# A change to a kernel

A Trainium2 kernel in raw Bass. Each change is traced through the code before it is run; then its result is given, and at the end why.

## The inputs

From the reference program:

~~~python
D_MODEL = 1024
BATCH = 1
SEQ = 256
DEPTH = 1
SSD_EXPAND = 2
D_INNER = SSD_EXPAND * D_MODEL
SSD_HEAD_DIM = 64
SSD_HEADS = D_INNER // SSD_HEAD_DIM
SSD_GROUPS = 8
SSD_STATE = 128
SSD_CONV = 5
SSD_CHUNK = 128
CONV_DIM = D_INNER + 2 * SSD_GROUPS * SSD_STATE
ATTN_HEAD_DIM = 64
ATTN_Q_HEADS = D_MODEL // ATTN_HEAD_DIM
ATTN_KV_HEADS = 4
ATTN_WIDTH = ATTN_Q_HEADS * ATTN_HEAD_DIM
KV_WIDTH = ATTN_KV_HEADS * ATTN_HEAD_DIM
WINDOW = 128
BLOCK = 128
N_BUCKETS = 32
MAX_DISTANCE = 128
D_FF = 4 * D_MODEL
EPS = 1e-6
IN_SPLITS = (D_INNER, CONV_DIM, 2 * SSD_HEADS, ATTN_WIDTH, KV_WIDTH, KV_WIDTH, 2 * D_MODEL)
N_IN = sum(IN_SPLITS)
GRID_W = 64
N_HEADS = 8
HEAD_DIM = 64
ATTN_WIDTH_2 = N_HEADS * HEAD_DIM
CONV_WIDTH = D_MODEL // 2
CONV_K = 3
WIN_ROWS_MAX = 8
WIN_COLS = 16
Q_COL_BLOCK = 16
KEY_COL_SPAN = 32
D_FF_2 = 4 * D_MODEL
NEG_INF = -1e30
PROJ_SPLITS = [ATTN_WIDTH_2, ATTN_WIDTH_2, ATTN_WIDTH_2, CONV_WIDTH, CONV_WIDTH, CONV_WIDTH, D_MODEL]
def setup_inputs(seed=0):
    out = dict(first_inputs(seed))
    for name, value in second_inputs(seed + 1).items():
        if name != "x":
            out[name + "_2"] = value
    return out
def setup_inputs(seed=0):
    import zlib
    import numpy as np
    out = dict(_drawn_inputs(seed))
    spreads = {}
    factors = {'attn_sink': 8.0,
     'norm1_g_2': 4.884,
     'q_norm_g_2': 64.0,
     'k_norm_g_2': 64.0,
     'norm2_g_2': 35.408,
     'rpb_2': 8.0}
    for name, (base, spread) in spreads.items():
        noise = np.random.default_rng([zlib.crc32(name.encode()), seed]).standard_normal(out[name].shape)
        drawn = base * np.exp(spread * noise) if base else spread * noise
        out[name] = __import__('jax').numpy.asarray(drawn.astype(out[name].dtype))
    for name, factor in factors.items():
        out[name] = (out[name] * factor).astype(out[name].dtype)
    return out
~~~

## The kernel

This version passes the check below. Parts that the changes do not touch are left out, as marked.

~~~python
import math
from contextlib import ExitStack
import concourse.bass as bass
from concourse import mybir
F32 = mybir.dt.float32
F32R = mybir.dt.float32r
I32 = mybir.dt.int32
ALU = mybir.AluOpType
ACT = mybir.ActivationFunctionType
AX_X = mybir.AxisListType.X
P = 128
TOK = 256
RT = TOK // P
D = 1024
EPS = 1e-6
NEG = -1e30
D_INNER = 2048
HEADS = 32
GROUPS = 8
PER_GROUP = HEADS // GROUPS
GW = D_INNER // GROUPS
CONV_TAPS = 5
XBC = 4096
XBC_CHUNKS = XBC // 512
PAD = 2
XROW = TOK + 2 * PAD
Q_HEADS = 16
HD = 64
COL_Z, COL_XBC, COL_DT, COL_Q, COL_KV, COL_GATE = 0, 2048, 6144, 6208, 7232, 7744
BIAS_W = 3 * P
REL_W = 512
LOG1P_TERMS = 8
HEADS2 = 8
RPB_ROWS, RPB_COLS = 15, 31
GRID_W = 64
XROW2 = TOK + 2
RAW_RING = 3
SPLIT_RING = 3
AHEAD = 2
PIECE = 2048
WARM = 12
S_Q = 0
S_KV = 2
S_Q1 = 5
KV_COLS = 512 + 64
KV_TILES = 3
S_XBC = 7
S_Z0 = 9
S_XBC1 = 11
S_Z = 25
S_GATE = 31
S_AO = 39
S_SO = 43
S_WO = 51
S_MI = 55
S_MO = 71
# ... lines 57 to 68 left out
SLOTS = 147
PARAMS = [
# ... lines 71 to 74 left out
PARAM_AT = {}
for _name, _width in PARAMS:
    PARAM_AT[_name] = (sum(w for n, w in PARAMS[:len(PARAM_AT)]), _width)
PARAM_COLS = sum(w for _, w in PARAMS)
FIRST_PARAMS = P + 32
TURN_AT = {18: 0, 19: 1, 20: 2, 21: 3, 22: 4, 24: 5}
WIDE_Q = (4, 5, 2, 3)
SILU_AT = {19: (2, 3), 21: (4,), 23: (5,), 25: (6,)}
TAPS_AT = {9: 0, 13: 1, 15: 2, 17: 3, 19: 4, 21: 5, 23: 6, 25: 7}
LAST_TAPS = 26
SQUARES_AT = {30: (0,), 32: (1,), 33: (2, 3), 34: (4,), 35: (5,), 36: (6,), 37: (7,)}
STRETCHES = [
# ... lines 87 to 94 left out
def tiles_of(part):
    return range(KV_TILES * part, min(KV_TILES * part + KV_TILES, 8))
# ... lines 97 to 100 left out
        before = sum(row[0] == name for row in table)
# ... lines 102 to 110 left out
def build(nc, w_stream, w_kv, x_in, params_in, table_in, onehot_in, gate_bias_in, post_in, rpb_in,
# ... lines 112 to 114 left out
    with ctx:
        base = (nc.sbuf_base + 31) // 32 * 32
        def at(name, shape, offset, dt=F32):
            return nc.alloc_sbuf_tensor_at(name, shape, dt, offset=base + offset)
# ... lines 119 to 123 left out
        def split_home(s):
            return (q2_hi, q2_lo) if s in (S_MI + 1, S_Q2 + 1) else (w_hi[s % SPLIT_RING], w_lo[s % SPLIT_RING])
        params = at("params", [P, PARAM_COLS], 73728)
        def param(name):
            first, width = PARAM_AT[name]
            return params[:, first:first + width]
# ... lines 130 to 141 left out
        def scratch(name, shape):
            n = 1
            for s in shape[1:]:
                n *= s
            start = (top[0] + 31) // 32 * 32
            top[0] = start + 4 * n
            return at(name, shape, start)
# ... lines 149 to 172 left out
        def acc_of(c):
            return conv_acc[c if c < 4 else c % 2]
        xtok_half = [at(f"xtok{i}", [P, RT, D], home) for i, home in enumerate((159584, 184160))]
        zg_half = [at(f"zg{i}", [P, RT, D], home) for i, home in enumerate((167776, 175968))]
        def xtok(rows, first, count):
            return xtok_half[first // D][:, rows, first % D:first % D + count]
        def zg(rows, first, count):
            return zg_half[first // D][:, rows, first % D:first % D + count]
# ... lines 181 to 238 left out
        ps = ctx.enter_context(nc.psum_tensor("ps", [P, 8, 512], F32))
        def sem(name):
            return ctx.enter_context(nc.semaphore(name))
# ... lines 242 to 248 left out
        act_chain, dve_chain = sem("act_chain"), sem("dve_chain")
# ... lines 250 to 264 left out
        cum_ready = sem("cum_ready")
        ndt_ready = sem("ndt_ready")
        decay_scaled, own_ready, x_state_ready = sem("decay_scaled"), sem("own_ready"), sem("x_state_ready")
        pool_chain = sem("pool_chain")
        adt_wide_ready, cum_hi_ready, tables_ready, cum_s_ready = (
            sem("adt_wide_ready"), sem("cum_hi_ready"), sem("tables_ready"), sem("cum_s_ready"))
# ... lines 271 to 285 left out
        def ready(eng, key):
            eng.wait_ge(*where[key][2])
        def emptied(eng, key):
            eng.wait_ge(drained[where[key][0]], where[key][1] + 1)
        def drain_of(key):
            return drained[where[key][0]], 1
        def bank(key):
            return where[key][0]
# ... lines 294 to 296 left out
            def claim(key, b):
                if uses[b]:
                    pe.wait_ge(drained[b], uses[b])
                where[key] = [b, uses[b], None]
                uses[b] += 1
            def fill_of(key):
                b = where[key][0]
                fills[b] += 1
                where[key][2] = (filled[b], fills[b])
                return filled[b], 1
            def three(o, act_hi, act_lo, hi, lo, weights_still, first, last):
                pairs = ([(hi, act_hi), (hi, act_lo), (lo, act_hi)] if weights_still
                         else [(act_hi, hi), (act_hi, lo), (act_lo, hi)])
                for n, (still, moving) in enumerate(pairs):
                    ins = pe.matmul(o, still, moving, start=first and n == 0, stop=last and n == 2,
                                    skip_group_check=True)
                return ins
# ... lines 314 to 363 left out
                def product(o, act, w, kt, tokens, cols, first, last):
                    k, c = 4 * part + kt, slice(kt * 512 + cols.start, kt * 512 + cols.stop)
                    a, b = act[:, k, tokens], w[:, c]
                    return pe.matmul(o, a if form == "tok" else b, b if form == "tok" else a, start=first, stop=last,
                                     skip_group_check=True)
# ... lines 369 to 474 left out
                def cols(kt, i):
                    return slice(kt * 512 + i * P, kt * 512 + i * P + P)
                def highs(i):
                    if opens:
                        claim((name, chunk, i), bank_of(i))
                    for kt in range(4):
                        pe.matmul(ps[:, bank_of(i), :], hi[:, cols(kt, i)], ht[:, :, 4 * part + kt, :],
                                  start=opens and kt == 0, stop=False, skip_group_check=True)
                def lows(i):
                    for kt in range(4):
                        ins = pe.matmul(ps[:, bank_of(i), 0:TOK], lo[:, cols(kt, i)],
                                        ht_hi[:, 4 * part + kt, :], start=False, stop=closes and kt == 3,
                                        skip_group_check=True)
                    return ins
# ... lines 489 to 613 left out
            def turn_pairs(name, source, count, first=0):
                for j in range(first, first + count):
                    key = (name, j)
                    b = 4 + j % 4
                    claim(key, b)
                    for i in range(2):
                        for r in range(RT):
                            f = (2 * j + i) * P
                            ins = pe.transpose(ps[:, b, i * TOK + r * P:i * TOK + r * P + P],
                                               source(r, f), ident)
                    ins.then_inc(*fill_of(key))
# ... lines 625 to 639 left out
            def norm_turn(j, parts):
                def part_ready(r, q, i):
                    if j == 0 and q % 2 == 0 and i == 0:
                        pe.wait_ge(hn_ready, 2 * r + q // 2 + 1)
                    if j == 3 and q % 2 == 0 and i == 0:
                        emptied(pe, ("wo2", q // 2, r))
                turn_rows(f"norm{j}", x_first if j == 0 else x, part_ready, parts)
            def norm_rows_turn(j, r):
                for k in range(2):
                    key = (f"norm{j}", r, k)
                    claim(key, 4 + 2 * r + k)
                    for i in range(4):
                        if i % 2 == 0:
                            pe.wait_ge(x_ready, 8 * (j - 1) + 4 * r + 2 * k + i // 2 + 1)
                        f = (4 * k + i) * P
                        ins = pe.transpose(ps[:, 4 + 2 * r + k, i * P:i * P + P], x[:, r, f:f + P], ident)
                    ins.then_inc(*fill_of(key))
            def first_turn():
                for r in range(RT):
                    key = ("ff0", r)
                    claim(key, 2 + r)
                    emptied(pe, ("mi", 0, r))
                    for i in range(4):
                        ins = pe.transpose(ps[:, 2 + r, i * P:i * P + P], ff_tmp[r][:, i * P:i * P + P], ident)
                    ins.then_inc(*fill_of(key))
            def mix_turn(j):
                def part_ready(r, q, i):
                    if q % 2 == 0 and i == 0:
                        pe.wait_ge(mixed_ready, 4 * j + 2 * r + q // 2 + 1)
                turn_rows(f"mix{j}", gates if j == 0 else gates2, part_ready, both_rows)
# ... lines 670 to 693 left out
            def values1(a):
                kv = 2 * (a % 4 // 2)
                claim(("a1o", a), 7)
                emptied(pe, ("a1p", a, 1))
                for jt in range(RT):
                    for e in range(2):
                        ins = pe.matmul(ps[e * HD:e * HD + HD, 7, 0:2 * P],
                                        v_tok[:, jt, (kv + e) * HD:(kv + e) * HD + HD],
                                        prob_t1[a % 2][:, jt, 2 * e:2 * e + 2], start=jt == 0, stop=jt == 1)
                ins.then_inc(*fill_of(("a1o", a)))
# ... lines 704 to 714 left out
            def conv_turn(c):
                pe.wait_ge(conv_silu, c + 1)
                for r in range(RT):
                    key = ("turn", c, r)
                    claim(key, 4 + 2 * (c in (2, 4)) + r)
                    for i in range(4):
                        src = acc_of(c)[:, i, r * P:r * P + P] if c < 4 else \
                            bc[:, 4 * (c - 4) + i, r * P:r * P + P]
                        ins = pe.transpose(ps[:, 4 + 2 * (c in (2, 4)) + r, i * P:i * P + P], src, ident)
                    ins.then_inc(*fill_of(key))
            def decay_sums():
                claim("sums", 7)
                pe.wait_ge(adt_ready, 1)
                for i, (m, c, d) in enumerate(((1, 0, 1), (0, 1, 0), (3, 1, 1), (2, 0, 0))):
                    ins = pe.matmul(ps[:, 7, i * HEADS:i * HEADS + HEADS], tri[:, m],
                                    adt[:, c, d * HEADS:d * HEADS + HEADS], start=True, stop=True)
                ins.then_inc(*fill_of("sums"))
            def ssd_diagonal(g):
                claim(("y", g), 4)
                pe.wait_ge(decay_scaled, 2 * (g + 1))
                for c in range(RT):
                    for h in range(PER_GROUP):
                        o = c * GW + h * HD
                        f = g * GW + h * HD
                        ins = pe.matmul(ps[:, 4, o:o + HD], decay[g % 2][c][:, h, :], xtok(c, f, HD),
                                        start=True, stop=True)
                ins.then_inc(*fill_of(("y", g)))
            def ssd_states(g):
                claim(("state", g), 7)
                pe.wait_ge(x_state_ready, 2 * (g + 1))
                for i in range(RT):
                    ins = pe.matmul(ps[:, 7, i * GW:i * GW + GW], btok[:, 1 - i, g * P:g * P + P],
                                    x_state[:, i, :], start=True, stop=True)
                ins.then_inc(*fill_of(("state", g)))
            def ssd_decay(g, c):
                pe.wait_ge(cum_s_ready, g + 1)
                for d in range(2):
                    key = ("decay", g, c, d)
                    claim(key, 5 + d)
                    pe.matmul(ps[:, 5 + d, :], cum_s[g % 2][:, 2 * c + d, :], cum_l[c][:, d, :, :],
                              start=True, stop=True).then_inc(*fill_of(key))
            def cumulate():
                claim("cum", 6)
                pe.wait_ge(adt_wide_ready, 1)
                for u in range(4):
                    pe.matmul(ps[:, 6, u * P:u * P + P], adt_wide[:, u].rearrange("p q h -> p (q h)"),
                              tri[:, u % 2], start=True, stop=False)
                    ins = pe.matmul(ps[:, 6, u * P:u * P + P], ndt_wide[:, u].rearrange("p q h -> p (q h)"),
                                    ident, start=False, stop=True)
                ins.then_inc(*fill_of("cum"))
            def ssd_cb(g):
                claim(("cb", g), 7)
                for c in range(RT):
                    ins = pe.matmul(ps[:, 7, c * P:c * P + P], bc[:, g, c * P:c * P + P],
                                    bc[:, 8 + g, c * P:c * P + P], start=True, stop=True)
                ins.then_inc(*fill_of(("cb", g)))
            def ssd_across(g):
                emptied(pe, ("state", g))
                claim(("off", g), 7)
                for i in range(RT):
                    ins = pe.matmul(ps[:, 7, i * GW:i * GW + GW], bc[:, 8 + g, i * P:i * P + P],
                                    state[:, i, :], start=True, stop=True)
                ins.then_inc(*fill_of(("off", g)))
# ... lines 778 to 889 left out
        def width(s):
            return len(tiles_of(slots[s][3])) * KV_COLS if slots[s][0] == "kv" else PIECE
# ... lines 892 to 925 left out
        def _(act):
            chain = [0]
            def link(ins):
                chain[0] += 1
                ins.then_inc(act_chain, 1)
                act.wait_ge(act_chain, chain[0])
            def split_hi(s):
                act.wait_ge(landed[s % RAW_RING], 16 * (s // RAW_RING + 1))
                if s == S_MI + 1:
                    act.wait_ge(piece_done, S_SO + 8)
                elif s == S_Q2 + 1:
                    act.wait_ge(piece_done, S_MO + 8)
                elif s >= SPLIT_RING:
                    act.wait_ge(piece_done, s - SPLIT_RING + 1)
                act.activation(split_home(s)[0][:, 0:width(s)], raw[s % RAW_RING][:, 0:width(s)],
                               ACT.Copy).then_inc(hi_ready, 1)
            def norm(j, source):
                for r in range(RT):
                    if j == 0:
                        act.wait_ge(x_landed[r], 16)
                        junk_out = x[:, r, :]
                    else:
                        junk_out = hn[:, r, :]
                    act.activation(junk_out, source[:, r, :], ACT.Square,
                                   accum_out=ssq[:, r:r + 1]).then_inc(ssq_ready, 1)
            def take_root(count, rows=slice(0, RT)):
                act.wait_ge(meansq_ready, count)
                act.activation(root[:, rows], rstd[:, rows], ACT.Sqrt).then_inc(root_ready, 1)
            turned = [0]
            def turned_hi_gain(name, j, dest, column):
                ready(act, (name, j))
                for i in range(2):
                    ins = act.activation(dest[:, 2 * j + i, :],
                                         ps[:, bank((name, j)), i * TOK:i * TOK + TOK],
                                         ACT.Copy, scale=column(2 * j + i))
                ins.then_inc(turned_hi, 1)
            def mix_hi(j):
                for q in range(4):
                    ready(act, (f"mix{j}", q))
                    act.activation(ht_hi[:, 2 * q:2 * q + 2, :],
                                   ps[:, bank((f"mix{j}", q)), :].rearrange("p (a b) -> p a b", a=2),
                                   ACT.Copy).then_inc(turned_hi, 1)
# ... lines 968 to 984 left out
            def norm_rows_hi(j, r):
                for k in range(2):
                    ready(act, (f"norm{j}", r, k))
                    for i in range(4):
                        f = 4 * k + i
                        ins = act.activation(ht_hi[:, f, r * P:r * P + P],
                                             ps[:, bank((f"norm{j}", r, k)), i * P:i * P + P],
                                             ACT.Copy, scale=gain[:, j, f:f + 1])
                    ins.then_inc(turned_hi, 1)
            def first_copies():
                for r in range(RT):
                    ready(act, ("mi", 0, r))
                    act.activation(ff_tmp[r][:, :], ps[:, r, :], ACT.Copy).then_inc(lows_out, 1)
            def first_hi():
                for r in range(RT):
                    ready(act, ("ff0", r))
                    act.activation(ff_hi[:, 0:4, r * P:r * P + P], ps[:, 2 + r, :].rearrange("p (f t) -> p f t", f=4),
                                   ACT.Copy).then_inc(ff_hi_ready, 1)
            def exps(a, logit, first, sink):
                act.wait_ge(negmax_ready, first + a + 1)
                k = a % 2
                for h in range(4):
                    ins = act.activation(logit[k][:, h, :], logit[k][:, h, :], ACT.Exp,
                                         bias=soft[:, k, 1, h:h + 1], accum_out=soft[:, k, 3, h:h + 1])
                if sink:
                    ins = act.activation(soft[:, k, 4, :], soft[:, k, 2, :], ACT.Exp)
                ins.then_inc(exp_ready, 1)
            def decay_exps(g, c):
                key = ("decay", g, c, 0)
                emptied(act, ("decay", g, c, 1))
                if g >= 2:
                    ready(act, ("y", g - 2))
                act.activation(decay[g % 2][c][:, :, :], ps[:, 5, :].rearrange("p (h l) -> p h l", h=PER_GROUP),
                               ACT.Exp).then_inc(*drain_of(key))
            def values_hi(a):
                r, tile = a // 4, 2 * (a % 4)
                ready(act, ("a1o", a))
                act.activation(ot_hi[:, tile:tile + 2, r * P:r * P + P],
                               ps[:, 7, 0:2 * P].rearrange("p (h i) -> p h i", h=2),
                               ACT.Copy).then_inc(ot_hi_ready, 1)
            def conv_active(c):
                act.wait_ge(conv_tapped, 4 * (c + 1))
                if c == 4:
                    ready(act, ("a1o", 7))
                dest = acc_of(c)[:, :, :] if c < 4 else bc[:, 4 * (c - 4):4 * (c - 4) + 4, :]
                act.activation(dest, acc_of(c)[:, :, :], ACT.Silu).then_inc(conv_silu, 1)
            def prob_out(name, a, half, prob_t):
                key = (name + "p", a, half)
                ready(act, key)
                act.activation(prob_t[a % 2][:, :, 2 * half:2 * half + 2, :],
                               ps[:, 6 + half, :].rearrange("p (j h i) -> p j h i", j=2, h=2),
                               ACT.Copy).then_inc(*drain_of(key))
# ... lines 1037 to 1069 left out
            for s in range(SLOTS):
# ... lines 1071 to 1123 left out
                if s in TURN_AT:
                    c = TURN_AT[s]
                    if c == 0:
                        act.wait_ge(ndt_ready, 1)
                    for r in range(RT):
                        ready(act, ("turn", c, r))
# ... lines 1130 to 1331 left out
        def _(dve):
            chain = [0]
            def link(ins):
                chain[0] += 1
                ins.then_inc(dve_chain, 1)
                dve.wait_ge(dve_chain, chain[0])
            def split_lo(s):
                dve.wait_ge(hi_ready, s + 1)
                hi, lo = split_home(s)
                dve.tensor_tensor(lo[:, 0:width(s)], raw[s % RAW_RING][:, 0:width(s)], hi[:, 0:width(s)].bitcast(F32),
                                  ALU.subtract).then_inc(lo_ready, 1)
            def mean(size, out, sums_in):
                return dve.tensor_scalar(out, sums_in, 1.0 / size, EPS, ALU.mult, ALU.add)
            squares, roots, highs = [0], [0], [0]
            def root_of(wait_squares):
                squares[0] += wait_squares
                dve.wait_ge(ssq_ready, squares[0])
                mean(D, rstd[:, :], ssq[:, 0:2]).then_inc(meansq_ready, 1)
                roots[0] += 1
                dve.wait_ge(root_ready, roots[0])
                link(dve.reciprocal(rstd[:, :], root[:, :]))
# ... lines 1353 to 1368 left out
            def norm_scale():
                root_of(2)
                link(dve.tensor_copy(row_scale[:, 0, :], rstd[:, :]))
                link(dve.tensor_tensor(row_scale[:, 1, :], rstd[:, :], rstd[:, :], ALU.mult))
                dve.tensor_tensor(row_scale[:, 2, :], row_scale[:, 1, :], row_scale[:, 1, :],
                                  ALU.mult).then_inc(scale_ready, 1)
            def turned_lo_gain(name, j, hi, lo, column):
                highs[0] += 1
                dve.wait_ge(turned_hi, highs[0])
                for i in range(2):
                    f = 2 * j + i
                    ins = dve.scalar_tensor_tensor(lo[:, f, :], ps[:, bank((name, j)), i * TOK:i * TOK + TOK],
                                                   column(f), hi[:, f, :].bitcast(F32),
                                                   ALU.mult, ALU.subtract)
                ins.then_inc(*drain_of((name, j)))
            def mix_lo(j):
                for q in range(4):
                    highs[0] += 1
                    dve.wait_ge(turned_hi, highs[0])
                    key = (f"mix{j}", q)
                    dve.tensor_tensor(ht_lo[:, 2 * q:2 * q + 2, :],
                                      ps[:, bank(key), :].rearrange("p (a b) -> p a b", a=2),
                                      ht_hi[:, 2 * q:2 * q + 2, :].bitcast(F32),
                                      ALU.subtract).then_inc(*drain_of(key))
# ... lines 1393 to 1395 left out
                def scaled_by_gain(n):
                    cols = slice(n * 512, n * 512 + 512)
                    dve.tensor_tensor(hn[:, r, cols], ps[:, 2 * n + r, :], g_post[:, which, cols],
                                      ALU.mult).then_inc(*drain_of((name, n, r)))
# ... lines 1400 to 1437 left out
            def first_squares():
                for r in range(RT):
                    dve.wait_ge(lows_out, r + 1)
                    dve.scalar_tensor_tensor(ff_tmp[r][:, :], ff_tmp[r][:, :], 0.0, ps[:, r, :], ALU.max,
                                             ALU.mult).then_inc(*drain_of(("mi", 0, r)))
            def first_lo():
                for r in range(RT):
                    dve.wait_ge(ff_hi_ready, r + 1)
                    dve.tensor_tensor(ff_lo[:, 0:4, r * P:r * P + P], ps[:, 2 + r, :].rearrange("p (f t) -> p f t", f=4),
                                      ff_hi[:, 0:4, r * P:r * P + P].bitcast(F32),
                                      ALU.subtract).then_inc(*drain_of(("ff0", r)))
# ... lines 1449 to 1495 left out
            def values_lo(a):
                r, tiles = a // 4, slice(2 * (a % 4), 2 * (a % 4) + 2)
                dve.wait_ge(ot_hi_ready, a + 1)
                dve.tensor_tensor(ot_lo[:, tiles, r * P:r * P + P],
                                  ps[:, 7, 0:2 * P].rearrange("p (h i) -> p h i", h=2),
                                  ot_hi[:, tiles, r * P:r * P + P].bitcast(F32),
                                  ALU.subtract).then_inc(*drain_of(("a1o", a)))
            def softmax_divide(a, logit, first, sink):
                k = a % 2
                dve.wait_ge(exp_ready, first + a + 1)
                if sink:
                    link(dve.tensor_tensor(soft[:, k, 3, :], soft[:, k, 3, :], soft[:, k, 4, :], ALU.add))
                link(dve.reciprocal(soft[:, k, 5, :], soft[:, k, 3, :]))
                for h in range(4):
                    ins = dve.tensor_scalar(logit[k][:, h, :], logit[k][:, h, :], soft[:, k, 5, h:h + 1],
                                            None, ALU.mult)
                ins.then_inc(prob_ready, 1)
# ... lines 1513 to 1530 left out
            def log_exponent():
                bits = dt[:, :, :].bitcast(I32)
                e, f, m = dtw[:, 0], dtw[:, 1], dtw[:, 2]
                link(dve.tensor_scalar(e.bitcast(I32), bits, 23, None, ALU.logical_shift_right))
                link(dve.tensor_scalar(m.bitcast(I32), bits, 0x007FFFFF, 0x3F800000, ALU.bitwise_and,
                                       ALU.bitwise_or))
                link(dve.tensor_copy(f, e.bitcast(I32)))
                link(dve.tensor_scalar(f, f, 127.0, -math.log(2.0), ALU.subtract, ALU.mult))
            def log_ratio():
                m, z, w = dtw[:, 2], dtw[:, 3], dtw[:, 4]
                link(dve.tensor_scalar(w, m, 1.0, None, ALU.add))
                link(dve.reciprocal(z, w))
                link(dve.scalar_tensor_tensor(z, m, 1.0, z, ALU.subtract, ALU.mult))
                link(dve.tensor_tensor(w, z, z, ALU.mult))
            def log_series(terms):
                w, p = dtw[:, 4], dtw[:, 5]
                for k in terms:
                    if k == LOG1P_TERMS:
                        link(dve.tensor_scalar(p, w, 1.0 / (2 * k + 1), None, ALU.mult))
                    else:
                        link(dve.scalar_tensor_tensor(p, p, 1.0 / (2 * k + 1), w, ALU.add, ALU.mult))
            def minus_log():
                f, z, p = dtw[:, 1], dtw[:, 3], dtw[:, 5]
                link(dve.scalar_tensor_tensor(p, p, 1.0, z, ALU.add, ALU.mult))
                dve.scalar_tensor_tensor(ndt[:, :, :], p, -2.0, f, ALU.mult, ALU.add).then_inc(ndt_ready, 1)
            def conv_taps(c, tiles):
                k = c % 2
                done = {}
                for n, tap in enumerate((0, 1, 3, 4)):
                    for i in tiles:
                        f = 4 * c + i
                        if n == 0:
                            dve.wait_ge(conv_tap0, 4 * c + i + 1)
                        else:
                            dve.wait_ge(dve_chain, done[i])
                        ins = dve.scalar_tensor_tensor(acc_of(c)[:, i, :], conv_in[k][:, i, tap:tap + TOK],
                                                       conv_w[:, tap, f:f + 1], acc_of(c)[:, i, :],
                                                       ALU.mult, ALU.add)
                        if n < 3:
                            chain[0] += 1
                            done[i] = chain[0]
                            ins.then_inc(dve_chain, 1)
                        else:
                            ins.then_inc(conv_tapped, 1)
            def per_head(values, count):
                return values.unsqueeze(2).to_broadcast([P, count, HD])
            def ssd_choose(g, c):
                ready(dve, ("decay", g, c, 0)), ready(dve, ("decay", g, c, 1))
                both = [ps[:, 5 + d, :].rearrange("p (h l) -> p h l", h=PER_GROUP) for d in range(2)]
                dve.copy_predicated(both[0], tri[:, 2].bitcast(I32).unsqueeze(1).to_broadcast([P, PER_GROUP, P]),
                                    both[1]).then_inc(*drain_of(("decay", g, c, 1)))
            def ssd_weigh(g, c):
                emptied(dve, ("decay", g, c, 0))
                if c == 0:
                    emptied(dve, ("cb", g))
                w = decay[g % 2][c]
                dve.tensor_tensor(w[:, :, :], w[:, :, :],
                                  cb[:, c, :].unsqueeze(1).to_broadcast([P, PER_GROUP, P]),
                                  ALU.mult).then_inc(decay_scaled, 1)
            def scan_slot(s):
                g, last = s - 28, s - 29
                if g < GROUPS:
                    ssd_choose(g, 0)
                    ssd_weigh(g, 0)
                if g < GROUPS:
                    own_terms(g)
                if g < GROUPS:
                    ssd_choose(g, 1)
                if g:
                    split_lo(s + 1)
                if g < GROUPS:
                    ssd_weigh(g, 1)
                else:
                    split_lo(s + 2)
                if s == S_GATE + 5:
                    dve.wait_ge(gate_bias_second, 32)
                    gate_bias(1)
                if last >= 0:
                    ssd_gate(last)
            def own_terms(g):
                for c in range(RT):
                    link(dve.tensor_tensor_reduce(own_out[:, :], cb[:, c, :], ident, 1.0, 0.0, ALU.mult, ALU.add,
                                                  own_cb[:, g, c:c + 1]))
                heads = slice(4 * g, 4 * g + 4)
                for c in range(RT):
                    ins = dve.scalar_tensor_tensor(own_skip[:, c, heads], dt[:, c, HEADS + 4 * g:HEADS + 4 * g + 4],
                                                   own_cb[:, g, c:c + 1], param("d_skip")[:, heads],
                                                   ALU.mult, ALU.add)
                ins.then_inc(own_ready, 1)
            def ssd_gate(g):
                own = xtok(all_rows, g * GW, GW)
                ready(dve, ("y", g))
                ready(dve, ("off", g))
                for i in range(RT):
                    ins = dve.tensor_tensor(y_off[:, i].rearrange("p (h d) -> p h d", h=PER_GROUP),
                                            ps[:, 7, i * GW:i * GW + GW].rearrange("p (h d) -> p h d", h=PER_GROUP),
                                            per_head(sums[:, i, 4 * g:4 * g + 4], 4), ALU.mult)
                ins.then_inc(*drain_of(("off", g)))
                dve.wait_ge(x_state_ready, 2 * (g + 1))
                dve.wait_ge(skip_ready, g + 1)
                dve.tensor_tensor(own, ps[:, 4, :].rearrange("p (c f) -> p c f", c=2), skipped[g % 2][:, :, :], ALU.add).then_inc(*drain_of(("y", g)))
                emptied(dve, ("off", g))
                emptied(dve, ("y", g))
                link(dve.tensor_tensor(own, own, y_off[:, :, :], ALU.add))
                if g == 0:
                    dve.wait_ge(z_first_silu, 1)
                elif g == 2:
                    emptied(dve, ("z", 1, 0)), emptied(dve, ("z", 1, 1))
                elif g == 4:
                    dve.wait_ge(z_last_silu, 1)
                dve.tensor_tensor(own, own, zg(all_rows, g * GW, GW), ALU.mult).then_inc(gated, 1)
            def gate_bias(chunk):
                for r in range(RT):
                    key = ("gate", chunk, r)
                    ready(dve, key)
                    v = gates[:, r, chunk * 512:chunk * 512 + 512]
                    dve.tensor_tensor(v, ps[:, bank(key), :], v, ALU.add).then_inc(*drain_of(key))
            def decay_tables():
                dve.wait_ge(cum_hi_ready, 1)
                dve.tensor_tensor(cum_lo[:, :, :], ps[:, 6, :].rearrange("p (u l) -> p u l", u=4),
                                  cum_hi[:, :, :].bitcast(F32), ALU.subtract).then_inc(*drain_of("cum"))
                link(dve.tensor_scalar(cum_sign[:, :, :], cum_hi[:, :, :].bitcast(F32), quad[:, 0:1], None, ALU.mult))
                emptied(dve, "cum")
                dve.scalar_tensor_tensor(cum[:, :, :], cum_lo[:, :, :], quad[:, 1:2], cum_sign[:, :, :],
                                         ALU.mult, ALU.add).then_inc(cum_ready, 1)
            def feed_forward(name, c):
                first = 8 * (name == "mi2") + c
                for half in range(2):
                    v = ff_sum[half]
                    dve.wait_ge(lows_out, 2 * first + half + 1)
                    for i in range(2):
                        key = (name, c, 2 * half + i)
                        dve.tensor_tensor(v[:, i, :], ps[:, bank(key), 0:TOK], v[:, i, :],
                                          ALU.add).then_inc(*drain_of(key))
                    emptied(dve, (name, c, 2 * half)), emptied(dve, (name, c, 2 * half + 1))
                    dve.scalar_tensor_tensor(v[:, :, :], v[:, :, :], 0.0, v[:, :, :], ALU.max,
                                             ALU.mult).then_inc(square_ready, 1)
                for half in range(2):
                    dve.wait_ge(ff_hi_ready, 2 * first + half + 1)
                    f = 4 * c + 2 * half
                    dve.tensor_tensor(ff_lo[:, f:f + 2, :], ff_sum[half][:, :, :],
                                      ff_hi[:, f:f + 2, :].bitcast(F32), ALU.subtract).then_inc(ff_ready, 1)
            def mix(j, dest, first, second):
                for r in range(RT):
                    for n in range(2):
                        a = dest[:, r, n * 512:n * 512 + 512]
                        b = dest[:, r, D + n * 512:D + n * 512 + 512]
                        key = (second, n, r)
                        ready(dve, key)
                        own, other = (a, b) if j == 0 else (b, a)
                        dve.tensor_tensor(own, ps[:, 2 * n + r, :], own, ALU.mult).then_inc(*drain_of(key))
                        emptied(dve, key)
                        emptied(dve, (first, n, r))
                        dve.tensor_tensor(a, a, b, ALU.add).then_inc(mixed_ready, 1)
            def gate_first(name, dest, half):
                for r in range(RT):
                    for n in range(2):
                        ready(dve, (name, n, r))
                        v = dest[:, r, half * D + n * 512:half * D + n * 512 + 512]
                        dve.tensor_tensor(v, ps[:, 2 * n + r, :], v, ALU.mult).then_inc(*drain_of((name, n, r)))
            norm_first(x_first)
            dve.wait_ge(half_landed, 16)
            dve.tensor_copy(w_hi[0][:, 0:512], raw[0][:, 0:512]).then_inc(quarter_hi[0], 1)
            for kt in range(2):
                cols = slice(512 * kt, 512 * kt + 512)
                dve.wait_ge(quarter_hi[kt], 1)
                dve.tensor_tensor(w_lo[0][:, cols], raw[0][:, cols], w_hi[0][:, cols].bitcast(F32),
                                  ALU.subtract).then_inc(half_lo, 1)
            dve.wait_ge(first_params_landed, 16)
            for j in range(4):
                turned_lo_gain("norm0", j, ht_hi, ht_lo, lambda f: gain[:, 0, f:f + 1])
                if j == 0:
                    dve.wait_ge(hi_ready, 1)
                    dve.tensor_tensor(w_lo[0][:, 1024:], raw[0][:, 1024:], w_hi[0][:, 1024:].bitcast(F32),
                                      ALU.subtract).then_inc(lo_ready, 1)
            split_lo(1)
            for s in range(SLOTS):
                if 28 <= s <= 36:
                    scan_slot(s)
                if 0 <= s - 10 < 8:
                    values_lo(s - 10)
                late = s in (S_WO - 1, S_MI - 1, S_WO2 - 1, S_MI2 - 1)
                if s == S_SO - 1:
                    dve.wait_ge(gate_ready, 1)
                    gate_first("ao", gates, 1)
                if s == LAST_TAPS:
                    conv_taps(7, (2, 3))
                if s + AHEAD < SLOTS and s != S_Q2 - 1 and not late and not 28 <= s < 37:
                    split_lo(s + AHEAD)
                if s == S_Q2 - 2:
                    split_lo(S_Q2 + 1)
                name, form, chunk, part, opens, closes = slots[s]
                if s == 0:
                    dve.wait_ge(params_landed, 16)
                if name == "kv" and closes:
                    for r in range(RT):
                        ready(dve, ("kv", 0, 1 + r))
                    link(dve.tensor_tensor(dtw[:, 0], ps[:, 6:8, 256:KV_COLS - 256],
                                           param("dt_bias").unsqueeze(1).to_broadcast([P, RT, 2 * HEADS]), ALU.add))
                    dve.scalar_tensor_tensor(dtw[:, 1], dtw[:, 0], -1.0, dtw[:, 0], ALU.mult,
                                             ALU.min).then_inc(dt_neg, 1)
                if name == "q" and closes and chunk:
                    for half in range(2):
                        dve.wait_ge(later_lows, half + 1)
                        for i in range(2 * half, 2 * half + 2):
                            v = q_t[:, 4 + i, ::-1]
                            dve.scalar_tensor_tensor(v, ps[:, WIDE_Q[i], 0:TOK], HD ** -0.5, v, ALU.mult,
                                                     ALU.add).then_inc(*drain_of(("q", 1, i)))
                if s == S_KV + 3:
                    softplus()
                if 0 <= s - 7 < 8:
                    softmax_sink(s - 7)
                if 0 <= s - 8 < 8 and s not in SILU_AT:
                    softmax_divide(s - 8, logit1, 0, True)
                if s in TAPS_AT:
                    conv_taps(TAPS_AT[s], (0, 1))
                if s - 1 in TAPS_AT and s != LAST_TAPS:
                    conv_taps(TAPS_AT[s - 1], (2, 3))
                if 0 <= s - 8 < 8 and s in SILU_AT:
                    softmax_divide(s - 8, logit1, 0, True)
                if s == 7:
                    log_exponent()
                if s == 8:
                    log_ratio()
                if s == 11:
                    log_series(range(LOG1P_TERMS, LOG1P_TERMS // 2, -1))
                if s == 12:
                    log_series(range(LOG1P_TERMS // 2, 0, -1))
                    minus_log()
                if s == 10:
                    emptied(dve, "sums")
                    for i in range(2):
                        ins = dve.tensor_tensor(sums[:, 2 + i, :], sums[:, 2 + i, :],
                                                dt[:, 1 - i, (1 - i) * HEADS:(1 - i) * HEADS + HEADS], ALU.mult)
                    ins.then_inc(state_scaled, 1)
                if s == 16:
                    dve.tensor_copy(adt_wide[:, :, :, :], adt[:, :, :].rearrange("p c (d h) -> p (c d) h", d=2)
                                    .unsqueeze(2).to_broadcast([P, 4, 4, HEADS]))
                    dve.memset(ndt_wide[:, :, 0:2, :], 0.0)
                    dve.tensor_copy(ndt_wide[:, :, 2:4, :], ndt[:, :, :].rearrange("p c (d h) -> p (c d) h", d=2)
                                    .unsqueeze(2).to_broadcast([P, 4, 2, HEADS])).then_inc(adt_wide_ready, 1)
                if s == 18:
                    decay_tables()
                if name == "gate" and closes and chunk != 1:
                    if chunk == 0:
                        dve.wait_ge(gate_bias_landed, 32)
                    if chunk == 2:
                        dve.wait_ge(gate_bias_rest, 32)
                    gate_bias(chunk)
                if s == 37:
                    dve.wait_ge(gsq_ready, 16)
                    mean(GW, gstat[:, 1, :], gstat[:, 0, :]).then_inc(gmean_ready, 1)
                    dve.wait_ge(groot_ready, 1)
                    link(dve.reciprocal(gstat[:, 1, :], gstat[:, 2, :]))
                    for g in range(GROUPS):
                        for c in range(RT):
                            v = xtok(c, g * GW, GW)
                            ins = dve.tensor_scalar(v, v, gstat[:, 1, 2 * g + c:2 * g + c + 1], None, ALU.mult)
                        ins.then_inc(y_normed, 1)
                if 38 <= s < 42:
                    for j in range(2 * (s - 38), 2 * (s - 38) + 2):
                        turned_lo_gain("yt", j, yt_hi, yt_lo, lambda f: ssd_gain[:, f:f + 1])
                if s == S_WO - 1:
                    mix(0, gates, "ao", "so")
                    mix_lo(0)
                if s == S_MI - 1:
                    dve.wait_ge(post_landed, 48)
                    post_norm("wo", 0, 0)
                    def between():
                        split_lo(S_MI + 1)
                        norm_rows_lo(1, 0)
                    post_norm("wo", 0, 1, between)
                    norm_rows_lo(1, 1)
                if s == S_MI:
                    norm_scale()
                if s == S_MI + 1:
                    first_squares()
                if s == S_MI + 2:
                    first_lo()
                if name in ("mi", "mi2") and closes and s != S_MI + 1:
                    feed_forward(name, chunk)
                if s == S_Q2 - 1:
                    for r in range(RT):
                        post_norm("mo", 1, r)
                        norm_rows_lo(2, r)
                if s == S_Q2:
                    norm_scale()
                if s == S_Q2:
                    dve.wait_ge(scale_ready, 2)
                    dve.tensor_copy(scale_wide[:, :, :], row_scale[:, 0, :].unsqueeze(2).to_broadcast([P, RT, P])
                                    ).then_inc(wide_ready, 1)
                if s == S_Q2 + 2:
                    ready(dve, "scale")
                    dve.tensor_copy(scale_row[:, 0, :], ps[:, 4, 0:TOK]).then_inc(*drain_of("scale"))
                    emptied(dve, "scale")
                    link(dve.tensor_tensor(scale_row[:, 1, :], scale_row[:, 0, :], scale_row[:, 0, :], ALU.mult))
                if name in ("q2", "k2") and closes:
                    part_of = 0 if name == "q2" else 1
                    for r in range(RT):
                        emptied(dve, (name, 0, r))
                        o = (2 * part_of + r) * HEADS2
                        dve.tensor_reduce(hstat[:, 0, o:o + HEADS2],
                                          ff_tmp[0][:, :].rearrange("p (h d) -> p h d", h=HEADS2), AX_X,
                                          ALU.add).then_inc(hsum_ready, 1)
                if s == S_K2 + 1:
                    dve.wait_ge(hsum_ready, 4)
                    mean(HD, hstat[:, 1, :], hstat[:, 0, :]).then_inc(hmean_ready, 1)
                    dve.wait_ge(hroot_ready, 1)
                    link(dve.reciprocal(hstat[:, 1, :], hstat[:, 2, :]))
                    for part_of in range(2):
                        for r in range(RT):
                            o = (2 * part_of + r) * HEADS2
                            v = qk2[:, r, part_of * 512:part_of * 512 + 512].rearrange("p (h d) -> p h d", h=HEADS2)
                            dve.tensor_tensor(v, v, per_head(hstat[:, 1, o:o + HEADS2], HEADS2),
                                              ALU.mult).then_inc(qk_normed, 1)
                if 0 <= s - 97 < 4:
                    a = s - 97
                    r, g = a // 2, a % 2
                    dve.wait_ge(ot_hi_ready, 8 + a + 1)
                    dve.tensor_tensor(o2_lo[:, 2 * g:2 * g + 2, r * P:r * P + P],
                                      ps[:, 7, 0:2 * P].rearrange("p (h i) -> p h i", h=2),
                                      o2_hi[:, 2 * g:2 * g + 2, r * P:r * P + P].bitcast(F32),
                                      ALU.subtract).then_inc(*drain_of(("a2o", a)))
                if 0 <= s - 94 < 4:
                    a = s - 94
                    r, g = a // 2, a % 2
                    if a == 0:
                        dve.wait_ge(bias2_masked, 2)
                    softmax_max("a2", a, logit2,
                                lambda half: bias2[:, r, 4 * g + half:4 * g + half + 3:2, :])
                if 0 <= s - 95 < 4:
                    softmax_divide(s - 95, logit2, 8, False)
                if s == S_CH2 + 2:
                    dve.wait_ge(pads_zero, 2)
                    for name_of, v, power in (("cc2", cc2, 1), ("ch2", ch2, None), ("cb2", cb2, 0)):
                        for i in range(4):
                            emptied(dve, (name_of, 0, i))
                        link(dve.tensor_tensor(v[:, :, 0, :], v[:, :, 0, :], v[:, :, 1, :], ALU.add))
                        if power is None:
                            dve.tensor_tensor(z2[:, :, 1:1 + TOK], v[:, :, 0, :], cc2[:, :, 0, :],
                                              ALU.mult).then_inc(gated2, 1)
                        else:
                            ins = dve.tensor_tensor(v[:, :, 0, :], v[:, :, 0, :],
                                                    scale_row[:, power, :].unsqueeze(1).to_broadcast([P, 4, TOK]),
                                                    ALU.mult)
                            ins.then_inc(conv_scaled, 1)
                            dve.wait_ge(conv_scaled, 2 - power)
                if s == S_CH2 + 3:
                    for i in range(4):
                        dve.wait_ge(tap2_ready, i + 1)
                        for tap in (0, 2):
                            link(dve.scalar_tensor_tensor(acc2[:, i, :], z2[:, i, tap:tap + TOK],
                                                          conv_w2[:, tap, i:i + 1], acc2[:, i, :],
                                                          ALU.mult, ALU.add))
                    dve.tensor_tensor(acc2[:, :, :], acc2[:, :, :], cb2[:, :, 0, :], ALU.mult).then_inc(conv2_ready, 1)
                if s == S_CH2 + 4:
                    dve.wait_ge(co_hi_ready, 1)
                    dve.tensor_tensor(co_lo[:, :, :], acc2[:, :, :], co_hi[:, :, :].bitcast(F32),
                                      ALU.subtract).then_inc(co_ready, 1)
                if s == S_CV2 - 1:
                    for chunk2 in range(4):
                        for r in range(RT):
                            emptied(dve, ("g2", chunk2, r))
                    gate_first("ab2", gates2, 0)
                if s == S_WO2 - 1:
                    mix(1, gates2, "ab2", "cv2")
                    mix_lo(1)
                if s == S_MI2 - 1:
                    add_residual("wo2")
                    for j in range(4):
                        if j == 2:
                            split_lo(S_MI2 + 1)
                        turned_lo_gain("norm3", j, ht_hi, ht_lo, lambda f: gain[:, 3, f:f + 1])
                if s == S_MI2:
                    norm_scale()
                if s == SLOTS - 1:
                    add_residual("mo2")
                if s in (S_WO - 1, S_WO2 - 1):
                    split_lo(s + AHEAD)
        @block.gpsimd
        def _(pool):
            chain = [0]
            def link(ins):
                chain[0] += 1
                ins.then_inc(pool_chain, 1)
                pool.wait_ge(pool_chain, chain[0])
            pool.wait_ge(half_landed, 16)
            pool.dma_start(table[0:32, :], table_in).then_inc(rel_landed, 16)
            pool.dma_start(onehot[:, :], onehot_in).then_inc(rel_landed, 16)
            pool.memset(table[32:33, :], 1.0).then_inc(row_one, 1)
            pool.wait_ge(row_one, 1)
            for i in range(2):
                for edge in (0, PAD + TOK):
                    ins = pool.memset(conv_in[i][:, :, edge:edge + PAD], 0.0)
            ins.then_inc(pads_zero, 1)
            emptied(pool, "rel")
            pool.dma_start(rel_scratch, rel_row[:, :]).then_inc(rel_saved, 16)
            pool.wait_ge(rel_saved, 16)
            pool.dma_start(bias1[:, :, :], bass.AP(tensor=rel_scratch.tensor, offset=0,
                                                   ap=[[1, P], [REL_W, Q_HEADS], [1, BIAS_W]])
                           ).then_inc(bias1_landed, 16)
            def state_inputs(g):
                if g:
                    ready(pool, ("state", g - 1))
                for i in range(RT):
                    pool.tensor_tensor(x_state[:, i, :].rearrange("p (h d) -> p h d", h=4),
                                       xtok(1 - i, g * GW, GW).rearrange("p (h d) -> p h d", h=4),
                                       sums[:, 2 + i, 4 * g:4 * g + 4].unsqueeze(2).to_broadcast([P, 4, HD]),
                                       ALU.mult).then_inc(x_state_ready, 1)
            pool.wait_ge(params_landed, 16)
            pool.wait_ge(cum_ready, 1)
            pool.tensor_scalar(cum_s[0][:, :, :], cum[:, :, :], quad[:, 10:11], quad[:, 18:19],
                               ALU.mult, ALU.add).then_inc(cum_s_ready, 1)
            pool.wait_ge(conv_silu, 8)
            pool.wait_ge(state_scaled, 1)
            for c in range(6):
                emptied(pool, ("turn", c, 0)), emptied(pool, ("turn", c, 1))
            for g in range(GROUPS):
                state_inputs(g)
                if g == 0:
                    for r in range(RT):
                        pool.dma_start(gates[:, r, 0:512], gate_bias_in[0:512].partition_broadcast(P)
                                       ).then_inc(gate_bias_landed, 16)
            pool.wait_ge(cum_s_ready, GROUPS)
            ready(pool, ("decay", GROUPS - 1, 1, 1))
            for cols, done in ((slice(512, 1024), gate_bias_second), (slice(1024, 2 * D), gate_bias_rest)):
                for r in range(RT):
                    pool.dma_start(gates[:, r, cols], gate_bias_in[cols].partition_broadcast(P)).then_inc(done, 16)
            pool.wait_ge(piece_done, S_SO)
            pool.dma_start(x[:, :, :], x_in.rearrange("(r p) n -> p r n", p=P)).then_inc(post_landed, 16)
            for i in range(2):
                pool.dma_start(g_post[:, i, :], post_in[i].partition_broadcast(P)).then_inc(post_landed, 16)
            pool.wait_ge(piece_done, S_MO + 2)
            count = 0
            for row in range(4):
                for row2 in range(4):
                    at0 = (row2 - row + 7) * RPB_COLS + 15 - (GRID_W - 1)
                    rows = slice((1 - row % 2) * GRID_W, (2 - row % 2) * GRID_W)
                    pool.dma_start(
                        bias2[rows, row // 2, :,
# ... lines 1971 to 1986 left out
    def pieces_tok(w, first, count):
        for c in range(count):
            v = w[:, first + 512 * c:first + 512 * c + 512].reshape(2, 4, P, 512).transpose(0, 2, 1, 3)
            yield v.reshape(2, P, PIECE)
    def pieces_acc(w):
        k = w.shape[0] // 256
        yield w.reshape(k, 2, P, 1024).transpose(0, 2, 1, 3).reshape(k, P, PIECE)
# ... lines 1994 to 2013 left out
    def feat(v):
        return v.reshape(-1, P).T
    def rows(v):
        return np.broadcast_to(v.reshape(1, -1), (P, v.size))
# ... lines 2018 to 2053 left out
def kernel(**inputs):
# ... lines 2055 to 2060 left out
    args = [nc.dram_tensor(k, v.shape, _mybir.dt.from_np(v.dtype), kind="ExternalInput").ap()
            for k, v in arrays.items()]
    rel_scratch = nc.dram_tensor("rel_scratch", (Q_HEADS, REL_W), F32, kind="Internal").ap()
    out = nc.dram_tensor("out_y", (TOK, D), F32, kind="ExternalOutput").ap()
# ... lines 2065 to 2068 left out
~~~

## The check

Each version is built for the chip and then run in the instruction-level simulator with its race detector on. The run must end, and the outputs must be finite and agree with the reference within bounds. A version can fail by a data race, a semaphore race, a deadlock, NaN or inf, wrong values, a read of memory that it has not written, or a refusal by the build. The simulator fills memory that was never written with NaN and refuses most reads of bytes that still belong to an earlier tile.

## Change 1, to the kernel above

~~~diff
--- before.py
+++ after.py
@@ -1752,9 +1752,9 @@
                     log_exponent()
                 if s == 8:
                     log_ratio()
-                if s == 11:
+                if s == 15:
                     log_series(range(LOG1P_TERMS, LOG1P_TERMS // 2, -1))
-                if s == 12:
+                if s == 16:
                     log_series(range(LOG1P_TERMS // 2, 0, -1))
                     minus_log()
                 if s == 10:
~~~

### Trace

1. The diff, hunk by hunk. There is one hunk with two altered lines, both inside the `@block` vector loop `for s in range(SLOTS)`.
 - `if s == 11:` becomes `if s == 15:`. It covers `log_series` for terms 8, 7, 6, 5, touching `dtw[:, 4]` and `dtw[:, 5]` and `dve_chain`.
 - `if s == 12:` becomes `if s == 16:`. It covers `log_series` for terms 4 to 1, then `minus_log()`, touching `dtw[:, 1]`, `dtw[:, 3]`, `dtw[:, 5]`, writing `ndt`, and incrementing `ndt_ready` by 1.
 No shape, bank or slot constant changes.

2. First line, `s == 15`. The input is `w`, written by `log_ratio()` at `s == 8` through `link`. Term 8 takes `if k == LOG1P_TERMS` and writes `p` from `w`; terms 7, 6, 5 read and write `p`. Every instruction is linked, so each waits for its own count. The initial `p` is written before it is read. Could another user overwrite `dtw[:, 1]`, `dtw[:, 3]` or `dtw[:, 4]` between slots 8 and 16? The printed users are the kv close, `log_exponent`, `log_ratio` and these functions; the kv close is over before slot 7. The placement of `dtw` and the body of `softplus` are left out, so aliasing of its bytes stays unsettled.

3. Chain counts. `link` and `conv_taps` both advance the one `chain[0]`. At slot 15, `conv_taps(2, (0, 1))` issues before the series; at slot 16 `conv_taps(2, (2, 3))` issues before it too. Counts are taken at the time of emission, so moving four or five links only renumbers them. The waits match the increments in program order.

4. Does the delayed `ndt_ready` close a cycle? The printed consumer is the scalar engine: `TURN_AT` has key 18 with `c == 0`, and `act.wait_ge(ndt_ready, 1)` stands there. The vector engine emits it in slot 16. Before it in that slot come `values_lo(6)`, `split_lo(18)` and `conv_taps(2, (2, 3))`. The first two wait on `ot_hi_ready` and `hi_ready`, and the taps wait on `conv_tap0`. The last needed tap0 count there is 4*2 + 3 + 1 = 12. The printed lines show no need for scalar slot 18 in those waits, though parts of the scalar loop are left out. No cycle appears in what is printed.

5. Second line, at `s == 16`. The slot emits, in this order:
 - four linked series steps for k = 4, 3, 2, 1;
 - the linked `p = (p + 1) * z`;
 - `dve.scalar_tensor_tensor(ndt[:, :, :], p, -2.0, f, ...).then_inc(ndt_ready, 1)`, with no `link` and no wait afterwards;
 - the `if s == 10:` block, skipped;
 - the `if s == 16:` block: `dve.tensor_copy(adt_wide..., adt...)`, `dve.memset(ndt_wide[:, :, 0:2, :], 0.0)`, then `dve.tensor_copy(ndt_wide[:, :, 2:4, :], ndt[:, :, :]...)`.
 The last of these reads all of `ndt`. Question: what makes that read wait for the write a few instructions earlier?

6. Candidates for the ordering. No `dve.wait_ge(ndt_ready, ...)` stands in the block. Neither the `adt_wide` copy nor the memset has a `wait_ge`, and neither is linked. The final `dve_chain` wait belongs to the instruction before the `ndt` write, so its count does not include that write. The Trainium skill, in its VectorE page, says the pipeline drain does not make a same-engine read-after-write safe, and that a semaphore is needed as the compiler treats it. It also reports that one intervening vector op removed the stale read in its measurement. Two ops intervene here, so values may come out right; that observation is not a synchronization edge for a race detector.

7. The earlier placement, for comparison. With `minus_log()` in slot 12, later vector waits in slots 13 to 16 lie between write and read. At slot 13 `conv_taps(1, (0, 1))` waits on `dve_chain` for instructions issued after the `ndt` write, and slots 14 and 15 do likewise. Those waits cover the in-order queue past the write. Moving the write into slot 16, after `conv_taps(2, (2, 3))`, removes every one of them. The kernel waits elsewhere on its own vector increments, such as `dve.wait_ge(scale_ready, 2)` before reading `row_scale`. The suspicion of step 5 therefore holds.

8. The remaining reader path. `adt_wide_ready` rides on the copy into `ndt_wide`, and `cumulate` waits for it, so the matmul side is unchanged. Scalar readers of `ndt`, if any, stay ordered behind `ndt_ready`.

9. Weighing. The `ndt` write and its read in slot 16 are two vector accesses to the same SBUF bytes with no semaphore between them, on every schedule. No hang is visible, and the operands keep their legal forms. The forecast is a data race on `ndt`, reported when the copy into `ndt_wide` runs. Hidden aliasing of `dtw` is a lesser and unproved risk.

Verdict before the run: it fails with a data race (chance of passing: 7 in 100).

### Result

The version failed with a data race.

~~~text
RaceCondition: Single-core race (core 0)
READ(ndt_111) without proper synchronization with prior op WRITE(ndt_111) which is DVE instruction #267, but this READ is only synchronized with DVE instructions through #266.
Prior Instruction I-8074 : DVE TensorScalarPtr wait:S[dve_chain]>=96 out=[dt.float32@ndt_111_set:[[128, 128], [1, 128]]] in=[dt.float32@dtw_91_set+640:[[768, 128], [1, 128]], -2, dt.float32@dtw_91_set+128:[[768, 128], [1, 128]]] op0=AluOpType.mult reverse0=False op1=AluOpType.add reverse1=False apply_transpose=False is_tensor_scalar_addr=False is_scalar_tensor_tensor=True is_tensor_tensor_scan=False negate_second_output=False  update:S[ndt_ready]++1
Current Instruction I-8077 : DVE TensorCopy out=[dt.float32@ndt_wide_118_set+64:[[512, 128], [128, 4], [1, 64]]] in=[dt.float32@ndt_111_set:[[128, 128], [32, 4], [0, 2], [1, 32]]]  update:S[adt_wide_ready]++1
~~~

## Trying a fix

Steps 5 to 7 found this fault: I-8074 is the `ndt` write of `minus_log()`, DVE instruction #267, and I-8077 is the copy into `ndt_wide`, synchronized only through #266. The read needs a wait on `ndt_ready`, which #267 already increments.

~~~diff
--- before.py
+++ after.py
@@ -1768,4 +1768,5 @@
                                     .unsqueeze(2).to_broadcast([P, 4, 4, HEADS]))
                     dve.memset(ndt_wide[:, :, 0:2, :], 0.0)
+                    dve.wait_ge(ndt_ready, 1)
                     dve.tensor_copy(ndt_wide[:, :, 2:4, :], ndt[:, :, :].rearrange("p c (d h) -> p (c d) h", d=2)
                                     .unsqueeze(2).to_broadcast([P, 4, 2, HEADS])).then_inc(adt_wide_ready, 1)
~~~

The wait counts the one printed increment of `ndt_ready`, issued earlier on the same queue, so it closes the race without a cycle. No count or allocation changes. The later series stays in slots 15 and 16. The `dtw` accesses up to the `ndt` write passed the detector in the failed run. Left-out readers or overlapping bytes remain a small risk. Chance of passing: 93 in 100.

The patched version passed the check.

The run confirms that the wait removes the race, with both moves kept; the patched version was not run on a chip. The patch cures the fault: the read now waits for the write itself. It gives up the freedom of that copy to start before the write is complete. Another place to mend is `minus_log()`, where a `dve.wait_ge(ndt_ready, 1)` after the `ndt` write would order it too.

## Why change 1 failed

A same-engine read-after-write on the vector engine needs a wait or an explicit drain: the Trainium skill's VectorE page says that the pipeline drain after each op does not make such a read safe. Before the change, the `dve_chain` waits of slots 13 to 16, in `softmax_divide` and `conv_taps`, supplied the order, because they count instructions issued after the `ndt` write.

Harm on a chip is not settled. The page measured stale reads between consecutive vector ops and found that one intervening op removed them. Two intervene here, and that measurement is no guarantee. Not run on a chip.

The trace in hindsight. The right cause was reached. Step 5's question, closed by steps 6 and 7, decided it.

Recounted: the `conv_tap0` count of 12 is 4*2 + 3 + 1, and two instructions do stand between write and read.

Step 2's doubt about `dtw` aliasing and step 4's about a cycle rested on left-out lines. The patched version keeps both moves and passed, so neither bites in the simulator there. Step 8's "Scalar readers of `ndt`" are none: the kernel has only the scalar wait on `ndt_ready`.

To carry over. When a write is moved later on the vector queue, check whether the waits that stood between it and a reader on the same queue still do. A write on that queue, even one that increments a semaphore, is unordered with a later reader on the same queue until an explicit drain, or a wait that counts that write or something ordered after it, stands on the queue between the two.
